# A change to a kernel

A Trainium2 kernel in raw Bass. Each change is traced through the code before it is run; then its result is given, and at the end why.

## The inputs

From the reference program:

~~~python
D_MODEL = 1024
BATCH = 1
SEQ = 1024
DEPTH = 1
D_MIX = D_MODEL
HY_WIDTH = D_MIX // 4
LRU_WIDTH = D_MIX // 4
MLA_HEADS = 8
MLA_V_DIM = (D_MIX - HY_WIDTH - LRU_WIDTH) // MLA_HEADS
MLA_NOPE_DIM = MLA_V_DIM
MLA_ROPE_DIM = MLA_V_DIM // 2
MLA_KV_LORA = 4 * MLA_V_DIM
MLA_Q_LORA = 12 * MLA_V_DIM
ROPE_THETA = 10000.0
Q_BLOCK = 128
HY_ORDER = 2
HY_SHORT_CONV = 3
HY_POS_EMB = 33
HY_FILTER_FFN = 64
HY_FAST_DECAY = 0.3
HY_SLOW_DECAY = 1.5
HY_DECAY_TARGET = 1e-2
LRU_BLOCKS = 4
LRU_BLOCK_WIDTH = LRU_WIDTH // LRU_BLOCKS
LRU_CONV = 4
LRU_C = 8.0
N_EXPERTS = 16
EC_CAPACITY_FACTOR = 2
EXPERT_FF = D_MODEL
EPS = 1e-5
IN_SIZES = [(HY_ORDER + 1) * HY_WIDTH, LRU_WIDTH, LRU_WIDTH, MLA_Q_LORA, MLA_KV_LORA, MLA_ROPE_DIM]
N_IN = sum(IN_SIZES)
IN_SPLITS = [int(v) for v in np.cumsum(IN_SIZES)[:-1]]
kernel_name = "hybrid_hyena_rglru_mla_ecmoe_encoder"
F32 = jnp.float32
~~~

The reference program's inputs, by name, type and shape:

~~~text
x: float32 [1, 1024, 1024]
ln_in_g: float32 [1024]
ln_in_b: float32 [1024]
w_in: float32 [1, 1024, 2336]
hy_conv_w: float32 [1, 3, 768]
hy_conv_b: float32 [1, 768]
hy_ffn_w1: float32 [1, 33, 64]
hy_ffn_b1: float32 [1, 64]
hy_sin_f1: float32 [1, 64]
hy_ffn_w2: float32 [1, 64, 64]
hy_ffn_b2: float32 [1, 64]
hy_sin_f2: float32 [1, 64]
hy_ffn_w3: float32 [1, 64, 1024]
hy_skip: float32 [1, 2, 256]
lru_conv_w: float32 [1, 4, 256]
lru_conv_b: float32 [1, 256]
lru_wa: float32 [1, 2, 4, 64, 64]
lru_ba: float32 [1, 2, 256]
lru_wx: float32 [1, 2, 4, 64, 64]
lru_bx: float32 [1, 2, 256]
lru_lambda: float32 [1, 2, 256]
mla_q_norm_g: float32 [1, 768]
mla_w_uq: float32 [1, 768, 768]
mla_kv_norm_g: float32 [1, 256]
mla_w_ukv: float32 [1, 256, 1024]
group_norm_g: float32 [1, 1024]
w_out: float32 [1, 1024, 1024]
ln_mix_g: float32 [1, 1024]
ln_mix_b: float32 [1, 1024]
router_w: float32 [1, 1024, 16]
exp_w_gate: float32 [1, 16, 1024, 1024]
exp_w_up: float32 [1, 16, 1024, 1024]
exp_w_down: float32 [1, 16, 1024, 1024]
ln_ffn_g: float32 [1, 1024]
ln_ffn_b: float32 [1, 1024]
~~~

## The kernel

This version passes the check below. Parts that the changes do not touch are left out, as marked.

~~~python
import numpy as np
import concourse.bass as bass
from concourse import mybir
from contextlib import ExitStack
F32 = mybir.dt.float32
F32R = mybir.dt.float32r
U32 = mybir.dt.uint32
ALU = mybir.AluOpType
ACT = mybir.ActivationFunctionType
AX = mybir.AxisListType
P = 128
D = 1024
T = 1024
KT = D // P
TT = T // P
HALF = 512
HYW = D // 4
LRW = D // 4
NH, DV, DR = 8, 64, 32
# ... lines 20 to 36 left out
def shape_constants():
# ... lines 38 to 48 left out
    lo, hi = np.log(1e-2) / 1.5, np.log(1e-2) / 0.3
    deltas = np.abs(np.linspace(lo, hi, HYW, dtype=f32))
# ... lines 51 to 69 left out
def encoder(nc, A, out):
    ctx = ExitStack()
    with ctx:
        def sem(name):
            return ctx.enter_context(nc.semaphore(name))
# ... lines 75 to 77 left out
        def mem(at, *dims, p0=0, p1=P):
            n = int(np.prod(dims))
            assert at + n <= WORDS
            return shaped(arena[p0:p1, at:at + n], dims)
# ... lines 82 to 89 left out
        def parts(at, *dims, p1=P):
            n = int(np.prod(dims))
            both = nc.alloc_sbuf_tensor_at(f"split_at_{at}_{dims[-1]}", [P, 2 * n], F32R, offset=ARENA_AT + 4 * at)
            return shaped(both[0:p1, 0:n], dims), shaped(both[0:p1, n:2 * n], dims), shaped(both[0:p1, 0:n].bitcast(F32), dims)
        def bank(b, n=1, p0=0, p1=P):
            return psum[p0:p1, HALF * b:HALF * (b + n)]
        def dram(name, shape):
            return nc.dram_tensor(name, shape, F32, kind="Internal").ap()
        xhat_dram = dram("xhat_scratch", [T, D])
        x1_dram = dram("x1_scratch", [T, D])
        acc_dram = dram("acc_scratch", [T, D])
        ident, ones = mem(0, 128), mem(128, 128)
# ... lines 102 to 126 left out
        xT = mem(9168, KT, T)
# ... lines 128 to 132 left out
        xr_in = mem(46032, 3, D)
# ... lines 134 to 136 left out
        win_w = mem(33744, 3, KT, 256)
# ... lines 138 to 151 left out
        hs = mem(17360, 2, T)
# ... lines 153 to 155 left out
        wq = mem(26576, 6, NH * DV)
        wqr = mem(29648, 6, NH * DR)
        wk, wv = mem(31184, 2, NH * DV), mem(32208, 2, NH * DV)
        cq, ckv = mem(39888, 6, T), mem(46032, 2, T)
        kr = mem(48080, T)
        sq = mem(49104, T)
        yT_hy = mem(50128, 2, T)
        v_at, o_at = mem(9168, TT, NH * DV), mem(27600, TT, NH * DV)
        rot = mem(784, 128)
        qrope, rtmp, rtmp_k = mem(25552, T), mem(52176, T), mem(25552, T)
        q_at = [mem(13264, NH // 2, T, p1=DQ), mem(976, NH // 2, T, p1=DQ)]
        k_at = [mem(19408, NH // 2, T, p1=DV), mem(33744, NH // 2, T, p1=DV)]
        qs = [parts(23504, T, p1=DQ), parts(39888, T, p1=DQ)]
        ks = [parts(37840, T, p1=DQ), parts(41936, T, p1=DQ)]
# ... lines 170 to 181 stand in the diff
        affT = mem(9168, T // 2, p1=NE2)
        WC, WS = 12, 4
        wraw = mem(28624, WC, 4 * HALF)
        wsplit = [parts(12240 + 4096 * i, 4, HALF) for i in range(WS)]
        xe, xeT, hidT = mem(976, 2, D), parts(3024, KT, CAP), parts(7120, KT, CAP)
        sil, hid, ye = mem(5072, 2, HALF), mem(6096, D), mem(9168, 2, D)
        best, idxs = mem(10192, 4, CAP, p1=NE2), mem(10704, CAP, p1=NE2).bitcast(U32)
        pick = mem(10832, 3, NE)
        gff, bff = mem(28624, D), mem(29648, D)
        fin = mem(16336, TT, D)
        fin_rstd = mem(696, TT)
        s_tab, s_par, s_wint, s_fmat = sem("tables_ld"), sem("params_ld"), sem("window_ld"), sem("filter_mats_ld")
        s_x = [sem(f"x_ld{i}") for i in range(3)]
        s_eps, s_parT, s_parc = sem("eps_set"), sem("params_turned"), sem("params_copied")
        s_fmm, s_arg, s_sin, s_f3 = sem("ffn_psum"), sem("sine_arg"), sem("sine_done"), sem("filter_psum")
        s_hw, s_hab = sem("filter_windowed"), sem("filter_folded")
        s_st, s_sd, s_xn, s_xst, s_xp, s_xT = sem("in_stats"), sem("in_root"), sem("in_normed"), sem("xhat_stored"), sem("x_turned"), sem("xT_done")
        s_dft, s_fodd, s_kf = sem("filter_sums_psum"), sem("filter_odd_copied"), sem("spectra_done")
        s_w = [sem(f"w_in_ld{i}") for i in range(3)]
        s_pj, s_pja, s_pjv = sem("proj_psum"), sem("proj_read_act"), sem("proj_read_dve")
        s_ut, s_uta, s_utv = sem("hyena_turned"), sem("hyena_copied_act"), sem("hyena_copied_dve")
        s_dmat = sem("dft_ld")
        s_fold, s_uf, s_yf, s_yfu = sem("folded"), sem("spectrum_psum"), sem("product_done"), sem("product_used")
        s_inv, s_od, s_z = sem("inverse_psum"), sem("odd_copied"), sem("z_done")
        s_hsd, s_hyn, s_hyT, s_hyc = sem("hyena_root"), sem("hyena_normed"), sem("hyena_back_psum"), sem("hyena_out")
        s_zero, s_lw, s_spa, s_spv = sem("zeroed"), sem("lru_w_ld"), sem("softplus_exp"), sem("softplus_done")
# ... lines 208 to 214 stand in the diff
        s_pta, s_ptv, s_pv, s_ov = sem("probsT_act"), sem("probsT_dve"), sem("pv_psum"), sem("o_done")
        s_osd, s_on, s_oT = sem("o_root"), sem("o_normed"), sem("o_turned")
        s_yh, s_yl = sem("mixer_high"), sem("mixer_split")
        s_wo, s_woh, s_wol = [sem(f"w_out_ld{i}") for i in range(2)], sem("w_out_high"), sem("w_out_split")
        s_gb, s_rw, s_gff = sem("gains_ld"), sem("router_w_ld"), sem("ffn_gains_ld")
        s_xh = [sem(f"xhat_ld{i}") for i in range(2)]
        s_res, s_mix, s_mixu, s_mst, s_msd, s_x1 = sem("residual"), sem("mix_psum"), sem("mix_read"), sem("mix_stats"), sem("mix_root"), sem("x1_done")
        s_x1st, s_acst, s_acc = [sem(f"x1_stored{i}") for i in range(2)], [sem(f"acc_stored{i}") for i in range(2)], sem("acc_scaled")
        s_x1p, s_x1ta, s_x1tv, s_lg = sem("x1_turned"), sem("x1T_act"), sem("x1T_dve"), sem("logits")
        s_rm, s_re, s_aff, s_afT = sem("router_max"), sem("router_exp"), sem("affinity"), sem("affinity_turned")
        s_topk, s_idxp, s_idxc = sem("topk_done"), sem("idx_turned"), sem("idx_ready")
        s_wc, s_wcu = [sem(f"expert_w_ld{c}") for c in range(WC)], sem("expert_w_used")
        s_ie, s_xe = sem("expert_idx"), [sem(f"xe_gathered{i}") for i in range(2)]
# ... lines 228 to 246 left out
        def flat(ap3):
            return ap3.rearrange("p a b -> p (a b)")
# ... lines 249 to 256 left out
        N_HY, I_LR, I_LG, I_KV, I_KR, I_CQ = 6, 6, 8, 10, 12, 13
        CHUNKS = [(256 * c, 256) for c in range(5)] + [(KV0, 256), (KR0, DR)] + [(CQ0 + 256 * c, 256) for c in range(3)]
        LAST = [1, 3, 5, 7, 9, 11, 12, 14, 16, 18]
        def chunk_of(i):
            return min(c for c in range(len(CHUNKS)) if LAST[c] >= i)
        def proj_bank(i):
            return 2 * (i % 2) if i < N_HY else 6 if i < I_LG else 4 + 2 * (i % 2)
        def proj_before(i):
            return max([j for j in range(i) if proj_bank(j) == proj_bank(i)], default=None)
        def dve_reads(i):
            return sum(j not in (I_LG, I_LG + 1, I_KR) for j in range(i + 1))
        def act_read(i):
            if i in (I_KV, I_KV + 1):
                return s_sq, i - I_KV + 1
# ... lines 271 to 277 stand in the diff
            return sum(kind != "rope" for kind, _ in HEADS[:u + 1])
        block = ctx.enter_context(nc.Block())
        @block.sync
        def _(sp):
            sp.dma_start(mem(0, 256), A["c_tab"]).then_inc(s_tab, 16)
            for i in range(3):
                sp.dma_start(xr_in[:, i, :], x_tok[:, i, :]).then_inc(s_x[i], 16)
            for at, src in ((C_HYW, A["hy_conv_w"][0].rearrange("k (m p) -> (k m) p", p=P)),
                            (C_HYB, A["hy_conv_b"][0].rearrange("(m p) -> m p", p=P)),
                            (C_LRW, A["lru_conv_w"][0].rearrange("k (m p) -> (k m) p", p=P)),
                            (C_LRB, A["lru_conv_b"][0].rearrange("(m p) -> m p", p=P)),
                            (C_BA, A["lru_ba"][0].rearrange("k (m p) -> (k m) p", p=P)),
                            (C_BX, A["lru_bx"][0].rearrange("k (m p) -> (k m) p", p=P)),
# ... lines 291 to 330 left out
            for dst, name, n_k, d0 in ((wq, "mla_w_uq", 6, 0), (wqr, "mla_w_uq", 6, DV), (wk, "mla_w_ukv", 2, 0), (wv, "mla_w_ukv", 2, DV)):
                w = dst.shape[2] // NH
                for k in range(n_k):
                    src = A[name][0, P * k:P * k + P, :].rearrange("p (h n) -> p h n", h=NH)[:, :, d0:d0 + w]
                    sp.dma_start(dst[:, k, :].rearrange("p (h n) -> p h n", h=NH), src).then_inc(s_mw, 16)
# ... lines 336 to 348 left out
            sp.wait_ge(s_qkl, 4)
            for k in range(KT):
                if k >= 2:
                    sp.wait_ge(s_wol, k - 1)
                sp.dma_start(wout_in[:, k % 2, :], A["w_out"][0, P * k:P * k + P, :]).then_inc(s_wo[k % 2], 16)
            sp.wait_ge(s_pv, NH * TT)
            for dst, src in ((gin, A["ln_in_g"]), (bin_, A["ln_in_b"]), (gmix, A["ln_mix_g"][0]), (bmix, A["ln_mix_b"][0])):
                sp.dma_start(dst, src.partition_broadcast(P)).then_inc(s_gb, 16)
            for i in range(2):
                sp.dma_start(xres[:, i, :], xh_tok[:, i, :]).then_inc(s_xh[i], 16)
# ... lines 359 to 361 left out
                if c < 8:
                    half, kind, k = c // 4, ("exp_w_gate", "exp_w_up")[c % 4 // 2], c % 2
                else:
                    half, kind, k = c % 2, "exp_w_down", (c - 8) // 2
                w = A[kind][0]
                w = w[e] if isinstance(e, int) else w[bass.ds(e, 1)].rearrange("a k n -> (a k) n")
                src = w[HALF * k:HALF * k + HALF, HALF * half:HALF * half + HALF]
                sp.dma_start(wraw[:, c].rearrange("p (k n) -> p k n", k=4), rows(src)).then_inc(s_wc[c], 16)
            load_chunk(0, 0)
            for i in range(TT):
                sp.wait_ge(s_x1, i + 1)
                sp.dma_start(x1_tok[:, i, :], x1t[:, i % 2, :]).then_inc(s_x1st[i % 2], 16)
                if i + 2 < TT:
# ... lines 375 to 386 stand in the diff
                    sp.wait_ge(s_wlo, WC * e + (c + 1 - WC))
                    load_chunk(e, c)
            sp.wait_ge(s_wlo, WC * (NE - 1) + 1)
            for dst, name in ((gff, "ln_ffn_g"), (bff, "ln_ffn_b")):
                sp.dma_start(dst, A[name][0].partition_broadcast(P)).then_inc(s_gff, 16)
            sp.wait_ge(s_sc, 16 * NE)
            for i in range(TT):
                sp.dma_start(fin[:, i, :], acc_tok[:, i, :]).then_inc(s_fx[i], 16)
            for i in range(TT):
                sp.wait_ge(s_fo, i + 1)
                sp.dma_start(out_tok[:, i, :], fin[:, i, :]).then_inc(s_out, 16)
            sp.wait_ge(s_out, 16 * TT)
        @block.gpsimd
        def _(pool):
            link = links(pool, s_pool)
            pool.memset(eps, EPS).then_inc(s_eps, 1)
            for nt in range(8):
# ... lines 404 to 408 left out
                pool.tensor_tensor(hf[:, nt, 1, :], fwd, bwd, ALU.subtract).then_inc(s_hab, 1)
# ... lines 410 to 413 left out
            for i in range(TT):
                res = xres[:, i % 2, :]
# ... lines 416 to 438 left out
            for c in range(WS):
                _, lo, hi = wsplit[c]
                pool.wait_ge(s_whi, c + 1)
                pool.tensor_tensor(flat(lo), wraw[:, c], flat(hi), ALU.subtract).then_inc(s_wlo, 1)
# ... lines 443 to 450 left out
            with pool.Fori(0, (NE - 4) // 4) as group:
                for i in range(2, 6):
                    finish(4 * group + i, i % 4, True)
# ... lines 454 to 460 left out
        def _(act):
# ... lines 462 to 471 left out
            def x_copy(i):
                act.wait_ge(s_xp, i + 1)
                src = bank(4 + 2 * (i % 2), 2)
                for k in range(KT):
# ... lines 476 to 494 left out
            for jt in range(4):
# ... lines 496 to 498 left out
                a(fodd[:, 0, :], bank(4 * (jt % 2) + 1), ACT.Copy).then_inc(s_fodd, 1)
                a(fodd[:, 1, :], bank(4 * (jt % 2) + 3), ACT.Copy).then_inc(s_fodd, 1)
            def hy_copy(m):
                act.wait_ge(s_ut, 2 * m + 1)
                a(g_hy[:, m // 2, :, 0, P * (m % 2):P * (m % 2) + P],
                  bank(4).rearrange("p (i c) -> p i c", i=4), ACT.Copy).then_inc(s_uta, 1)
# ... lines 505 to 514 left out
            def odd_copies(o):
                for i in range(4):
# ... lines 517 to 519 left out
                    a(odd, bank(i)[:, HYW:], ACT.Copy).then_inc(s_od, 1)
# ... lines 521 to 537 left out
            for c in range(2):
                act.wait_ge(s_hyT, c + 1)
                a(yT_hy[:, c, HALF:T], bank(2 * c), ACT.Copy)
                a(yT_hy[:, c, HALF - 1::-1], bank(2 * c + 1), ACT.Copy).then_inc(s_hyc, 1)
# ... lines 542 to 565 left out
            squares(I_KV, 0)
            gates(0)
            squares(I_KV + 1, 1)
            gates(1)
            rms_root(rb, 2, KVL)
            act.wait_ge(s_pj, I_KR + 1)
            act.wait_ge(s_zero, 2)
            a(kr[DV:DQ, :], bank(proj_bank(I_KR), 2, DV, DQ), ACT.Copy).then_inc(s_pja, 1)
            gates(2)
            squares(I_CQ, 2)
            squares(I_CQ + 1, 3)
            gates(3)
            for c in range(2, 6):
# ... lines 579 to 587 stand in the diff
                a(sq, hs[:, c, :], ACT.Square).then_inc(s_sq, 1)
            rms_root(rb_lru, 10, LRW)
            def heads_copy(u):
                act.wait_ge(s_hp, u + 1)
                kind, i = HEADS[u]
                if kind == "rope":
                    if i:
                        act.wait_ge(s_qro, 1)
                    dst, src = qrope, bank(heads_bank(u), 2)
                else:
                    at = (k_at if kind == "key" else q_at)[i // 2]
                    dst, src = at[0:DV, 2 * i % 4, :], bank(heads_bank(u), 2, 0, DV)
                a(dst, src, ACT.Copy).then_inc(s_hpa, 1)
            def head_high(h, part):
                if h >= 2:
                    act.wait_ge(s_qk, TT * (h - 1))
                if part == 0:
                    a(qs[h % 2][0][0:DQ, :], q_at[h // 4][:, h % 4, :], ACT.Copy).then_inc(s_qkh, 1)
                else:
                    a(ks[h % 2][0][0:DV, :], k_at[h // 4][:, h % 4, :], ACT.Copy).then_inc(s_qkh, 1)
            def rotary_high(slot):
                a(ks[slot][0][DV:DQ, :], kr[DV:DQ, :], ACT.Copy).then_inc(s_qkh, 1)
            def probs_copy(n):
                act.wait_ge(s_tr, 2 * n + 1)
                if n >= 2:
                    act.wait_ge(s_pv, n - 1)
                a(pT[:, n % 2, 0:HALF], bank(4), ACT.Copy).then_inc(s_pta, 1)
            for u in range(len(HEADS)):
# ... lines 616 to 623 left out
            act.wait_ge(s_hp, len(HEADS))
            act.wait_ge(s_hpa, len(HEADS))
            act.wait_ge(s_hpv, dve_heads(len(HEADS) - 1))
            act.wait_ge(s_qro, 2)
            for n in range(NH * TT):
                h, qt = divmod(n, TT)
                act.wait_ge(s_nm, n + 1)
                if n >= 2:
                    act.wait_ge(s_tr, 2 * (n - 1))
                a(p_at[:, n % 2, :], bank(2 * (n % 2), 2), ACT.Exp, scale=SCALE, bias=nm[:, n % 2:n % 2 + 1],
                  accum_out=rsum[:, n % 4:n % 4 + 1]).then_inc(s_exp, 1)
                if n >= 1:
                    probs_copy(n - 1)
                if n == 0:
                    rotary_high(1)
                if h + 1 < NH and qt in (1, 3):
                    head_high(h + 1, qt // 2)
                if n in WOUT_AT:
# ... lines 642 to 657 stand in the diff
                if t < TT:
                    act.wait_ge(s_ov, NH * TT - TT + t + 1)
                    link(a(o_sq, o_at[:, t, :], ACT.Square, accum_out=ass[:, t:t + 1]))
                    a(asd[:, t:t + 1], ass[:, t:t + 1], ACT.Sqrt, scale=1.0 / (NH * DV), bias=eps).then_inc(s_osd, 1)
                if t:
                    y_copy(t - 1)
            def router_exp(i):
                act.wait_ge(s_rm, i + 1)
                a(aff[:, i % 4, 32 * (i // 4):32 * (i // 4) + NE], bank(6)[:, NE * (i % 2):NE * (i % 2) + NE], ACT.Exp, bias=rmx[:, i % 2:i % 2 + 1],
                  accum_out=rsm[:, i % 2:i % 2 + 1]).then_inc(s_re, 1)
            for i in range(TT + 2):
                if i < TT:
                    act.wait_ge(s_mst, i + 1)
                    a(sd[:, i % 2:i % 2 + 1], mv[:, i % 2, 1:2], ACT.Sqrt, bias=eps).then_inc(s_msd, 1)
                    act.wait_ge(s_x1, i + 1)
# ... lines 673 to 679 stand in the diff
                if 1 <= i <= TT:
                    act.wait_ge(s_x1p, 2 * i - 1)
                    if i >= 3:
                        act.wait_ge(s_lg, i - 2)
                    a(x1T[(i - 1) % 2][:, 0:HALF], bank(4), ACT.Copy).then_inc(s_x1ta, 1)
                if i >= 2:
                    router_exp(i - 2)
            def high(e, c):
                act.wait_ge(s_wc[c], 16 * e + 16)
                if not (isinstance(e, int) and WC * e + c < WS):
                    act.wait_ge(s_wcu, WC * e + (c + 1 - WS))
                a(flat(wsplit[c % WS][0]), wraw[:, c], ACT.Copy).then_inc(s_whi, 1)
            def turned(dst, b, bank_, event, n, done):
                act.wait_ge(event, n)
                a(flat(dst[0])[:, HALF * b:HALF * b + HALF], bank(bank_), ACT.Copy).then_inc(done, 1)
            def expert(e, slot, first, last):
                for c in range(WC):
                    ahead = c + WS - 1
                    if (ahead < WC or not last) and not (first and slot == 0 and ahead < WS):
                        high(e + ahead // WC, ahead % WC)
                    if c in (1, 5):
                        act.wait_ge(s_wcu, WC * e + (c + 1))
# ... lines 702 to 706 left out
                    if c == 10:
                        act.wait_ge(s_wcu, WC * e + 11)
                        if not first:
                            act.wait_ge(s_sc, 16 * e - 16)
                        a(ye[:, slot, 0:HALF], bank(6), ACT.Copy, scale=gate_e[:, slot:slot + 1]).then_inc(s_yea, 1)
# ... lines 712 to 728 left out
            for i in range(TT):
# ... lines 730 to 733 left out
                a(fin[:, i, :], fin[:, i, :], ACT.Copy, scale=fin_rstd[:, i:i + 1]).then_inc(s_fn, 1)
        @block.tensor
        def _(pe):
            mm = pe.matmul
            def x_turn(i):
# ... lines 739 to 741 left out
                for k in range(KT):
                    ins = pe.transpose(bank(4 + 2 * (i % 2), 2)[:, P * k:P * k + P], xr_in[:, i % 3, P * k:P * k + P], ident)
# ... lines 744 to 748 left out
            pe.transpose(bank(0)[:, 0:N_PAR], prow, ident[0:N_PAR, 0:N_PAR]).then_inc(s_parT, 1)
            pe.transpose(bank(1, p1=FFN)[:, 0:4], frow, ident[0:4, 0:4]).then_inc(s_parT, 1)
# ... lines 751 to 780 left out
            def project(i):
                c = chunk_of(i)
                c0, w = PROJ[i]
                at = c0 - CHUNKS[c][0]
                p0 = DV if i == I_KR else 0
                pe.wait_ge(s_w[c % 3], 16 * (c // 3 + 1))
                before = proj_before(i)
                if before is not None:
                    pe.wait_ge(*act_read(before))
                    pe.wait_ge(s_pjv, dve_reads(before))
                for k in range(KT):
                    for j in range(2):
                        ins = mm(bank(proj_bank(i) + j, 1, p0, p0 + w), win_w[:, c % 3, k, at:at + w], xT[:, k, HALF * j:HALF * j + HALF],
                                 start=(k == 0), stop=(k == KT - 1))
                ins.then_inc(s_pj, 1)
            def hy_turn(m):
                pe.wait_ge(s_pjv, m + 1)
                for half in range(2):
                    if m:
                        pe.wait_ge((s_uta, s_utv)[half], m)
                    for i in range(4):
                        t0 = HALF * half + P * i
                        ins = pe.transpose(bank(4 + half)[:, P * i:P * i + P], u_hy[:, m, t0:t0 + P], ident)
                    ins.then_inc(s_ut, 1)
            pe.wait_ge(s_kf, 16)
            for m in range(N_HY):
                project(m)
# ... lines 808 to 839 left out
            project(I_LR)
            conv(1)
            pe.wait_ge(s_yf, 16)
            for i in range(I_LR + 1, I_KV):
                project(i)
            pe.wait_ge(s_hyn, 1)
            for c in range(2):
                for half in range(2):
                    for i in range(4):
                        ins = pe.transpose(bank(2 * c + half)[:, P * i:P * i + P], zbuf[:, i, half, P * c:P * c + P], ident)
                ins.then_inc(s_hyT, 1)
            def gates(q):
                d, c = divmod(q, 2)
# ... lines 853 to 860 left out
                        ins = mm(bank(g), lruw[:, 4 * d + 2 * g + c, :], xr[:, c, HALF * j:HALF * j + HALF], start=True, stop=True)
                    ins.then_inc(s_gmm, 1)
            def sum_squares(n, first, last):
                if n == 2 or n == 8:
                    pe.wait_ge(s_rsd, 1 if n == 2 else 2)
                pe.wait_ge(s_sq, n + 1)
                for j in range(2):
                    ins = mm(bank(2 + j), ones, sq[:, HALF * j:HALF * j + HALF], start=first, stop=last)
                ins.then_inc(s_ssq, 1)
            project(I_KV)
            gates(0)
            project(I_KV + 1)
            sum_squares(0, True, False)
# ... lines 874 to 879 stand in the diff
            pe.wait_ge(s_gact, 6)
# ... lines 881 to 887 stand in the diff
            gates(3)
            for c in range(2, 6):
                project(I_CQ + c)
                sum_squares(1 + c, False, False)
            sum_squares(7, False, True)
            pe.wait_ge(s_mw, 16 * 16)
            pe.wait_ge(s_rb, 1)
# ... lines 895 to 901 stand in the diff
            sum_squares(8, True, False)
            sum_squares(9, False, True)
            for u, (kind, i) in enumerate(HEADS):
                if u == 0:
                    pe.wait_ge(*act_read(len(PROJ) - 1))
                    pe.wait_ge(s_pjv, dve_reads(len(PROJ) - 1))
                if u >= 2:
                    pe.wait_ge(s_hpa, u - 1)
                    pe.wait_ge(s_hpv, dve_heads(u - 2))
                if kind == "rope" and i == 0:
                    pe.wait_ge(s_rb, 2)
                w, src, n_k = {"key": (wk, ckv, 2), "query": (wq, cq, 6), "rope": (wqr, cq, 6)}[kind]
                for k in range(n_k):
                    for j in range(2):
                        ins = mm(bank(heads_bank(u) + j), w[:, k, P * i:P * i + P], src[:, k, HALF * j:HALF * j + HALF], start=(k == 0), stop=(k == n_k - 1))
                ins.then_inc(s_hp, 1)
                if u and HEADS[u - 1][0] == "rope":
                    r = HEADS[u - 1][1]
                    pe.wait_ge(s_hpa, u)
                    if r:
                        pe.wait_ge(s_qro, r)
                    else:
                        pe.wait_ge(s_rsd, 3)
                    for j in range(2):
                        ins = mm(bank(2 + j), rot, qrope[:, HALF * j:HALF * j + HALF], start=True, stop=True)
                    ins.then_inc(s_krm, 1)
            def scores(n):
# ... lines 929 to 936 stand in the diff
                    pe.wait_ge(s_exp, n - 1)
                q, k = qs[h % 2], ks[h % 2]
                for j in range(2):
                    out_, qc, kc = bank(2 * (n % 2) + j), slice(P * qt, P * qt + P), slice(HALF * j, HALF * j + HALF)
                    mm(out_, q[0][0:DQ, qc], k[0][0:DQ, kc], start=True, stop=False)
                    mm(out_, q[0][0:DQ, qc], k[1][0:DQ, kc], start=False, stop=False)
                    ins = mm(out_, q[1][0:DQ, qc], k[0][0:DQ, kc], start=False, stop=True)
                ins.then_inc(s_qk, 1)
            def probs_turn(n):
                pe.wait_ge(s_exp, n + 1)
                if n == 0:
                    pe.wait_ge(s_hpa, len(HEADS))
                    pe.wait_ge(s_hpv, dve_heads(len(HEADS) - 1))
                for b in range(2):
                    if n:
                        pe.wait_ge((s_pta, s_ptv)[b], n)
                    for k in range(4):
                        ins = pe.transpose(bank(4 + b)[:, P * k:P * k + P], p_at[:, n % 2, HALF * b + P * k:HALF * b + P * k + P], ident)
                    ins.then_inc(s_tr, 1)
            def pv(n):
# ... lines 957 to 960 left out
                    pe.wait_ge(s_ov, n)
                for k in range(KT):
                    ins = mm(bank(7)[:, DV * (n % 2):DV * (n % 2) + DV], pT[:, n % 2, P * k:P * k + P], v_at[:, k, DV * h:DV * h + DV],
                             start=(k == 0), stop=(k == KT - 1))
                ins.then_inc(s_pv, 1)
            scores(0)
            N = NH * TT
            for n in range(N):
                h, qt = divmod(n, TT)
                if n + 1 < N:
                    scores(n + 1)
                probs_turn(n)
# ... lines 973 to 984 stand in the diff
                for b in range(2):
                    if i:
                        pe.wait_ge((s_x1ta, s_x1tv)[b], i)
                    for k in range(4):
                        ins = pe.transpose(bank(4 + b)[:, P * k:P * k + P], x1t[:, i % 2, HALF * b + P * k:HALF * b + P * k + P], ident)
                    ins.then_inc(s_x1p, 1)
            def logits(i):
                pe.wait_ge(s_x1ta, i + 1)
                pe.wait_ge(s_x1tv, i + 1)
                if i == 0:
                    pe.wait_ge(s_rw, 16)
                if i:
                    pe.wait_ge(s_re, i)
                for k in range(KT):
# ... lines 999 to 1008 stand in the diff
                        high, low = y[k][0][:, P * i:P * i + P], y[k][1][:, P * i:P * i + P]
                        for j in range(2):
                            out_, cols = bank(2 * (i % 2) + j), slice(HALF * j, HALF * j + HALF)
                            mm(out_, high, wout[k][0][:, cols], start=(k == 0), stop=False)
                            mm(out_, high, wout[k][1][:, cols], start=False, stop=False)
                            ins = mm(out_, low, wout[k][0][:, cols], start=False, stop=(k == KT - 1))
                    ins.then_inc(s_mix, 1)
                if 1 <= i <= TT:
                    x1_turn(i - 1)
                if 2 <= i <= TT + 1:
                    logits(i - 2)
            pe.wait_ge(s_aff, TT)
            for i in range(4):
                ins = pe.transpose(bank(7, p1=NE2)[:, P * i:P * i + P], aff[:, i, :], ident)
            ins.then_inc(s_afT, 1)
            pe.wait_ge(s_topk, 1)
            for i in range(4):
                ins = pe.transpose(bank(4)[:, NE2 * i:NE2 * i + NE2], best[:, i, :], ident[0:NE2, 0:NE2])
            ins.then_inc(s_idxp, 1)
            def xe_turn(e, slot, b, bank_):
                if b == 0:
                    pe.wait_ge(s_xe[slot], 16 if isinstance(e, int) and e < 2 else 8 * e + (16 if slot == 0 else 8))
                for k in range(4):
                    ins = pe.transpose(bank(bank_)[:, P * k:P * k + P], xe[:, slot, HALF * b + P * k:HALF * b + P * k + P], ident)
                ins.then_inc(s_xep, 1)
            def hid_turn(e, b):
# ... lines 1035 to 1037 left out
                for k in range(4):
                    ins = pe.transpose(bank(4)[:, P * k:P * k + P], hid[:, HALF * b + P * k:HALF * b + P * k + P], ident)
                ins.then_inc(s_ht, 1)
            def expert(e, slot, last):
                zero = isinstance(e, int) and e == 0
                for c in range(WC):
# ... lines 1044 to 1055 left out
                    pe.wait_ge(s_wlo, WC * e + (c + 1))
                    whi, wlo = wsplit[c % WS][0:2]
                    first, last_k = k0 == 0, k0 + 3
                    for k in range(k0, k0 + 4):
                        mm(bank(out_bank), src[0][:, k, :], whi[:, k % 4, :], start=(k == 0), stop=False)
                        mm(bank(out_bank), src[0][:, k, :], wlo[:, k % 4, :], start=False, stop=False)
                        ins = mm(bank(out_bank), src[1][:, k, :], whi[:, k % 4, :], start=False, stop=(k == KT - 1))
# ... lines 1063 to 1085 left out
        def _(v):
            link = links(v, s_dve)
            stt, tt, ts = v.scalar_tensor_tensor, v.tensor_tensor, v.tensor_scalar
            def sine_args(layer):
                for j in range(2):
# ... lines 1091 to 1094 left out
                    link(ts(n, n, MAGIC, None, ALU.subtract))
# ... lines 1096 to 1098 left out
            def stats(x, st_, mv_):
                v.bn_stats(st_[:, 0:6], x[:, 0:HALF])
                link(v.bn_stats(st_[:, 6:12], x[:, HALF:D]))
                return v.bn_aggr(mv_, st_)
            def norm_rows(x, root, inv, mv_):
                link(v.reciprocal(inv, root))
                return ts(x, x, mv_[:, 0:1], inv, ALU.subtract, ALU.mult)
# ... lines 1106 to 1132 left out
            for jt in range(4):
                b0 = 4 * (jt % 2)
                v.wait_ge(s_fodd, 2 * jt + 2)
                for part in range(2):
                    even, oddp = by_order(bank(b0 + 2 * part)), by_order(fodd[:, part, :])
                    tt(kf[:, :, jt, part, :], even, oddp, ALU.add).then_inc(s_kf, 1)
                    if part == 0:
                        tt(kf[:, :, 4 + jt, part, :], even, oddp, ALU.subtract).then_inc(s_kf, 1)
                    else:
                        tt(kf[:, :, 4 + jt, part, :], oddp, even, ALU.subtract).then_inc(s_kf, 1)
# ... lines 1143 to 1146 left out
            for m in range(N_HY):
# ... lines 1148 to 1150 left out
                lo = reverse(m, 1, HALF)
                stt(u[:, 0:HALF], y[:, HALF - 1:T - 1], w0, u[:, 0:HALF], ALU.mult, ALU.add)
                link(stt(lo, y[:, 0:HALF - 1], w0, lo, ALU.mult, ALU.add))
                lo = reverse(m, 0, HALF)
                stt(u[:, 0:HALF - 1], y[:, HALF + 1:], w2, u[:, 0:HALF - 1], ALU.mult, ALU.add)
                stt(lo, y[:, 1:HALF + 1], w2, lo, ALU.mult, ALU.add).then_inc(s_pjv, 1)
# ... lines 1157 to 1166 left out
            def conv(o, z):
                tt(pm[:, 0], z[:, :, 0, :], z[:, :, 1, :], ALU.add)
                tt(pm[:, 1], z[:, :, 0, :], z[:, :, 1, :], ALU.subtract).then_inc(s_fold, 1)
                tt(tsk.rearrange("p i h c -> p (i h) c"), z.rearrange("p i h c -> p (i h) c"),
                   skipb[:, o, :].unsqueeze(1).to_broadcast([P, 8, HYW]), ALU.mult)
                for f in range(8):
# ... lines 1173 to 1185 left out
                    tt(y[:, 0:HYW], t1[:, 0:HYW], t2[:, 0:HYW], ALU.subtract)
# ... lines 1187 to 1189 left out
                for i in range(4):
# ... lines 1191 to 1194 left out
                    link(tt(s[:, 1, :], s[:, 1, :], odd, ALU.subtract))
# ... lines 1196 to 1226 left out
            def scan(q):
                d, c = divmod(q, 2)
# ... lines 1229 to 1235 left out
                if d == 0:
                    v.tensor_tensor_scan(hs[:, c, :], la_, lx_, 0.0, ALU.mult, ALU.add).then_inc(s_lv, 1)
                else:
                    link(v.tensor_tensor_scan(ld[:, ::-1], la_[:, ::-1], lx_[:, ::-1], 0.0, ALU.mult, ALU.add))
                    v.wait_ge(s_lv, 2 * c + 2)
                    tt(hs[:, c, :], hs[:, c, :], ld, ALU.add).then_inc(s_lv, 1)
                    v.wait_ge(s_lv, 2 * q + 2)
                    tt(hs[:, c, :], hs[:, c, :], gelu[:, c, :], ALU.mult).then_inc(s_hsg, 1)
# ... lines 1244 to 1252 left out
            for c in range(2):
                ins = tt(ckv[:, c, :], ckv[:, c, :], rb, ALU.mult)
            ins.then_inc(s_rb, 1)
            v.wait_ge(s_rope, 48)
            v.wait_ge(s_krm, 1)
            tt(rtmp_k[DV:DQ, :], bank(0, 2, DV, DQ), sin_t[DV:DQ, :], ALU.mult)
            link(tt(kr[DV:DQ, :], kr[DV:DQ, :], cos_t[DV:DQ, :], ALU.mult))
            tt(kr[DV:DQ, :], kr[DV:DQ, :], rtmp_k[DV:DQ, :], ALU.add).then_inc(s_kro, 1)
            v.wait_ge(s_kro, 1)
            scan(2)
            for c in range(6):
                latent(I_CQ + c, cq[:, c, :], par[:, C_QG + c:C_QG + c + 1])
                if c == 1:
# ... lines 1266 to 1280 stand in the diff
                v.wait_ge(s_hp, u + 1)
                v.tensor_copy(at[0:DV, (2 * i + 1) % 4, :], bank(heads_bank(u), 2, DV, P)).then_inc(s_hpv, 1)
            def rope(i):
                v.wait_ge(s_krm, 2 + i)
                tt(rtmp, bank(2, 2), sin_t, ALU.mult)
                link(tt(qrope, qrope, cos_t, ALU.mult))
                for h in range(4):
                    rows_ = slice(DR * h, DR * h + DR)
                    ins = tt(q_at[i][DV:DQ, h, :], qrope[rows_, :], rtmp[rows_, :], ALU.add)
                ins.then_inc(s_qro, 1)
            def head_low(h, part):
                v.wait_ge(s_qkh, (1 if h == 0 else 2 * h + 3) + part)
                if part == 0:
                    _, lo, hi = qs[h % 2]
                    tt(lo[0:DQ, :], q_at[h // 4][:, h % 4, :], hi[0:DQ, :], ALU.subtract).then_inc(s_qkl, 1)
                else:
                    _, lo, hi = ks[h % 2]
                    tt(lo[0:DV, :], k_at[h // 4][:, h % 4, :], hi[0:DV, :], ALU.subtract).then_inc(s_qkl, 1)
            def rotary_low(slot):
                v.wait_ge(s_qkh, 3 + slot)
                _, lo, hi = ks[slot]
                tt(lo[DV:DQ, :], kr[DV:DQ, :], hi[DV:DQ, :], ALU.subtract).then_inc(s_qkl, 1)
            for u, (kind, i) in enumerate(HEADS):
                if kind != "rope":
# ... lines 1305 to 1311 stand in the diff
                        ins = tt(hs[:, c, :], hs[:, c, :], rb_lru, ALU.mult)
                    ins.then_inc(s_rb, 1)
                if u == U_HEAD0 + 1:
                    head_low(0, 0)
                    head_low(0, 1)
                    rotary_low(0)
            def row_max(n):
                v.wait_ge(s_qk, n + 1)
                link(v.tensor_reduce(mx[:, n % 2:n % 2 + 1], bank(2 * (n % 2), 2), AX.X, ALU.max))
                ts(nm[:, n % 2:n % 2 + 1], mx[:, n % 2:n % 2 + 1], -SCALE, None, ALU.mult).then_inc(s_nm, 1)
            def probs_copy(n):
                v.wait_ge(s_tr, 2 * n + 2)
                if n >= 2:
                    v.wait_ge(s_pv, n - 1)
                v.tensor_copy(pT[:, n % 2, HALF:], bank(5)).then_inc(s_ptv, 1)
            def output(n):
                h, qt = divmod(n, TT)
                v.wait_ge(s_pv, n + 1)
                link(v.reciprocal(rinv[:, n % 2:n % 2 + 1], rsum[:, n % 4:n % 4 + 1]))
                ts(o_at[:, qt, DV * h:DV * h + DV], bank(7)[:, DV * (n % 2):DV * (n % 2) + DV], rinv[:, n % 2:n % 2 + 1], None, ALU.mult).then_inc(s_ov, 1)
            N = NH * TT
            for n in range(N):
                h, qt = divmod(n, TT)
                row_max(n)
                if n >= 1:
                    probs_copy(n - 1)
                if n >= 2:
                    output(n - 2)
                if n == 0:
                    rotary_low(1)
                if h + 1 < NH and qt in (2, 4):
                    head_low(h + 1, qt // 2 - 1)
                if n in WOUT_AT:
                    k = WOUT_AT.index(n)
# ... lines 1346 to 1366 stand in the diff
                    link(v.reciprocal(ars[:, t:t + 1], asd[:, t:t + 1]))
                    ts(o_at[:, t, :], o_at[:, t, :], ars[:, t:t + 1], None, ALU.mult).then_inc(s_on, 1)
                if t:
                    y_copy(t - 1)
            def router(i):
                b, b1 = i % 2, i % 2 + 1
                lgt = bank(6)[:, NE * b:NE * b + NE]
                v.wait_ge(s_lg, i + 1)
                v.tensor_reduce(rmx[:, b:b1], lgt, AX.X, ALU.max, negate=True).then_inc(s_rm, 1)
                v.wait_ge(s_re, i + 1)
                link(v.reciprocal(rri[:, b:b1], rsm[:, b:b1]))
                e_ = aff[:, i % 4, 32 * (i // 4):32 * (i // 4) + NE]
                ts(e_, e_, rri[:, b:b1], None, ALU.mult).then_inc(s_aff, 1)
            link(v.memset(aff, 0.0))
            for i in range(TT + 2):
                if i < TT:
                    b = i % 2
                    x = x1t[:, b, :]
# ... lines 1385 to 1390 left out
                    stt(x, xres[:, b, :], ALPHA, bank(2 * b, 2), ALU.mult, ALU.add).then_inc(s_mixu, 1)
# ... lines 1392 to 1395 left out
                    link(stt(x, x, mv[:, b, 0:1], gmix, ALU.subtract, ALU.mult))
# ... lines 1397 to 1426 left out
            link(tt(hi_a, lo_i, hi_i, ALU.subtract))
            link(tt(hi_a, hi_a, first, ALU.mult))
            tt(idx_t, hi_a, hi_i, ALU.add).then_inc(s_idxc, 1)
            def low(e, c):
                v.wait_ge(s_whi, WC * e + (c + 1))
                _, lo, hi = wsplit[c % WS]
                tt(flat(lo), wraw[:, c], flat(hi), ALU.subtract).then_inc(s_wlo, 1)
            def turned(dst, b, bank_, high_done, n, done):
                v.wait_ge(high_done, n)
                h = slice(HALF * b, HALF * b + HALF)
                tt(flat(dst[1])[:, h], bank(bank_), flat(dst[2])[:, h], ALU.subtract).then_inc(done, 1)
            def expert(e, slot, first, last):
                for c in range(WC):
                    ahead = c + WS - 1
                    if (ahead < WC or not last) and not (first and slot == 0 and ahead < WS):
                        low(e + ahead // WC, ahead % WC)
                    if c in (3, 7):
                        f = c // 4
                        v.wait_ge(s_sil, 2 * e + f + 1)
                        v.wait_ge(s_wcu, WC * e + (c + 1))
# ... lines 1447 to 1451 left out
                    if c == 11:
                        v.wait_ge(s_wcu, WC * e + WC)
# ... lines 1454 to 1467 left out
            for i in range(TT):
# ... lines 1469 to 1472 left out
                stt(x, x, mv[:, b, 0:1], gff, ALU.subtract, ALU.mult).then_inc(s_fg, 1)
# ... lines 1474 to 1479 left out
def kernel(**inputs):
# ... lines 1481 to 1490 left out
    out = nc.dram_tensor("out_0", (1, T, D), F32, kind="ExternalOutput").ap()
# ... lines 1492 to 1494 left out
~~~

## The check

Each version is built for the chip and then run in the instruction-level simulator with its race detector on. The run must end, and the outputs must be finite and agree with the reference within bounds. A version can fail by a data race, a semaphore race, a deadlock, NaN or inf, wrong values, a read of memory that it has not written, or a refusal by the build. The simulator fills memory that was never written with NaN and refuses most reads of bytes that still belong to an earlier tile.

## Change 1, to the kernel above

~~~diff
--- before.py
+++ after.py
@@ -170,12 +170,12 @@
         pT, p_at = mem(43984, 2, T), mem(46032, 2, T)
         wout_in = mem(48080, 2, D)
         wout = [parts(at, D) for at in (5072, 7120, 13264, 15312, 19408, 21456, 25552, 31696)]
-        y_hy, y_lru = parts(33744, 2, T), parts(46032, 2, T)
+        y_hy, y_lru = parts(33744, 2, T), parts(976, 2, T)
         y_at = [parts(37840, 2, T), parts(41936, 2, T)]
         gin, bin_ = mem(9168, D), mem(10192, D)
         gmix, bmix = mem(11216, D), mem(12240, D)
         o_sq = mem(52176, HALF)
-        xres, x1t = mem(976, 2, D), mem(3024, 2, D)
+        xres, x1t = mem(46032, 2, D), mem(48080, 2, D)
         x1T = [mem(27600, D), mem(52176, D)]
         rw = mem(24528, KT, NE)
         accb = mem(50128, 2, D)
@@ -208,7 +208,7 @@
         s_gmm, s_gact, s_lact, s_lv, s_hsg = sem("gates_psum"), sem("gates_read"), sem("lru_act"), sem("lru_dve"), sem("lru_gated")
         s_sq, s_ssq, s_rsd, s_rb = sem("squares"), sem("squares_summed"), sem("rms_root"), sem("rms_applied")
         s_mw, s_rope, s_krm, s_kro = sem("mla_w_ld"), sem("rope_ld"), sem("kr_partner_psum"), sem("kr_roped")
-        s_vmm, s_va, s_vv = sem("v_psum"), sem("v_copied_act"), sem("v_copied_dve")
+        s_vmm, s_va = sem("v_psum"), sem("v_copied")
         s_hp, s_hpa, s_hpv = sem("heads_psum"), sem("heads_copied_act"), sem("heads_copied_dve")
         s_qro, s_qkh, s_qkl = sem("queries_roped"), sem("head_high"), sem("head_split")
         s_qk, s_nm, s_exp, s_tr = sem("scores_psum"), sem("neg_max"), sem("exp_done"), sem("probs_turned")
@@ -271,7 +271,9 @@
             return (s_sq, i - I_CQ + 3) if i >= I_CQ else (s_pja, min(i, I_KV) + 1)
         HEADS = [("key", i) for i in range(4)] + [("rope", 0), ("query", 0), ("rope", 1), ("query", 1), ("query", 2), ("query", 3)]
         U_HEAD0 = HEADS.index(("query", 0))
+        N_UNIT = NH * TT
         WOUT_AT = [TT * h + qt for h in range(3, 7) for qt in (5, 7)]
+        GROUPS_AT = [N_UNIT - 7, N_UNIT - 5, N_UNIT - 3, N_UNIT - 2]
         def heads_bank(u):
             return 4 + 2 * (u % 2)
         def dve_heads(u):
@@ -375,12 +377,12 @@
                     sp.wait_ge(s_mixu, i + 1)
                     sp.dma_start(xres[:, i % 2, :], xh_tok[:, i + 2, :]).then_inc(s_xh[i % 2], 16)
             sp.wait_ge(s_mix, TT)
-            for c in range(1, 10):
+            for c in range(1, 8):
                 load_chunk(0, c)
             sp.wait_ge(s_lg, TT)
             for i in range(2):
                 sp.wait_ge(s_acst[i], 16 * TT // 2)
-            for c in (10, 11):
+            for c in range(8, WC):
                 load_chunk(0, c)
             with sp.Fori(1, NE) as e:
                 for c in range(WC):
@@ -579,9 +581,9 @@
                 squares(I_CQ + c, 2 + c)
             act.wait_ge(s_rb, 1)
             rms_root(rb, 8, QL)
-            for t in range(0, TT, 2):
+            for t in range(TT):
                 act.wait_ge(s_vmm, t + 1)
-                a(v_at[:, t, :], bank(0), ACT.Copy).then_inc(s_va, 1)
+                a(v_at[:, t, :], bank(t % 2), ACT.Copy).then_inc(s_va, 1)
             for c in range(2):
                 act.wait_ge(s_hsg, c + 1)
                 act.wait_ge(s_ssq, 8 + c)
@@ -642,16 +644,15 @@
                     k = WOUT_AT.index(n)
                     act.wait_ge(s_wo[k % 2], 16 * (k // 2 + 1))
                     a(wout[k][0], wout_in[:, k % 2, :], ACT.Copy, scale=par[:, C_GN + k:C_GN + k + 1]).then_inc(s_woh, 1)
+                if n in GROUPS_AT:
+                    g, c = divmod(GROUPS_AT.index(n), 2)
+                    act.wait_ge(s_qkl, 2 * NH + 2)
+                    act.wait_ge(s_rb, 3)
+                    a((y_hy, y_lru)[g][0][:, c, :], (yT_hy, hs)[g][:, c, :], ACT.Copy).then_inc(s_yh, 1)
             probs_copy(NH * TT - 1)
-            act.wait_ge(s_qkl, 2 * NH + 2)
-            a(flat(y_hy[0]), flat(yT_hy), ACT.Copy).then_inc(s_yh, 1)
-            act.wait_ge(s_pv, NH * TT)
-            act.wait_ge(s_wol, KT)
-            act.wait_ge(s_rb, 3)
-            a(flat(y_lru[0]), flat(hs), ACT.Copy).then_inc(s_yh, 1)
             def y_copy(t):
                 act.wait_ge(s_oT, t + 1)
-                o4 = bank(t % 2).rearrange("p (c t) -> p c t", c=4)
+                o4 = bank(6 + t % 2).rearrange("p (c t) -> p c t", c=4)
                 a(y_at[0][0][:, :, P * t:P * t + P], o4[:, 0:2, :], ACT.Copy)
                 a(y_at[1][0][:, :, P * t:P * t + P], o4[:, 2:4, :], ACT.Copy).then_inc(s_yh, 1)
             for t in range(TT + 1):
@@ -673,7 +674,7 @@
                     if i >= 2:
                         act.wait_ge(s_acst[i % 2], 16 * (i // 2))
                     else:
-                        act.wait_ge(s_yl, 1)
+                        act.wait_ge(s_yl, 2)
                     a(accb[:, i % 2, :], x1t[:, i % 2, :], ACT.Copy, scale=ALPHA).then_inc(s_acc, 1)
                     act.wait_ge(s_acc, i + 1)
                     act.dma_start(acc_tok[:, i, :], accb[:, i % 2, :]).then_inc(s_acst[i % 2], 16)
@@ -874,6 +875,7 @@
             gates(1)
             sum_squares(1, False, True)
             project(I_KR)
+            project(I_CQ)
             gates(2)
             pe.wait_ge(s_rope, 48)
             pe.wait_ge(*act_read(I_KR))
@@ -881,7 +883,6 @@
             for j in range(2):
                 ins = mm(bank(j), rot, kr[:, HALF * j:HALF * j + HALF], start=True, stop=True)
             ins.then_inc(s_krm, 1)
-            project(I_CQ)
             project(I_CQ + 1)
             sum_squares(2, True, False)
             pe.wait_ge(s_kro, 1)
@@ -895,7 +896,7 @@
             pe.wait_ge(s_gact, 8)
             for t in range(TT):
                 if t >= 2:
-                    pe.wait_ge((s_va, s_vv)[t % 2], t // 2)
+                    pe.wait_ge(s_va, t - 1)
                 for k in range(2):
                     ins = mm(bank(t % 2), ckv[:, k, P * t:P * t + P], wv[:, k, :], start=(k == 0), stop=(k == 1))
                 ins.then_inc(s_vmm, 1)
@@ -929,8 +930,7 @@
                 h, qt = divmod(n, TT)
                 if n == 0:
                     pe.wait_ge(s_qro, 2)
-                    pe.wait_ge(s_va, TT // 2)
-                    pe.wait_ge(s_vv, TT // 2)
+                    pe.wait_ge(s_va, TT)
                 if qt == 0:
                     pe.wait_ge(s_qkl, 3 if h == 0 else 2 * h + 4)
                 if n >= 2:
@@ -973,12 +973,12 @@
                 if n:
                     pv(n - 1)
             pv(N - 1)
-            for t in range(TT):
+            def y_turn(t):
                 pe.wait_ge(s_on, t + 1)
                 if t >= 2:
-                    pe.wait_ge(s_yl, t + 1)
+                    pe.wait_ge(s_yl, 4 + t - 1)
                 for c in range(4):
-                    ins = pe.transpose(bank(t % 2)[:, P * c:P * c + P], o_at[:, t, P * c:P * c + P], ident)
+                    ins = pe.transpose(bank(6 + t % 2)[:, P * c:P * c + P], o_at[:, t, P * c:P * c + P], ident)
                 ins.then_inc(s_oT, 1)
             def x1_turn(i):
                 pe.wait_ge(s_x1, i + 1)
@@ -999,10 +999,13 @@
                     ins = mm(bank(6)[:, NE * (i % 2):NE * (i % 2) + NE], x1T[i % 2][:, P * k:P * k + P], rw[:, k, :], start=(k == 0), stop=(k == KT - 1))
                 ins.then_inc(s_lg, 1)
             pe.wait_ge(s_wol, KT)
-            pe.wait_ge(s_yl, TT + 2)
             y = [(group[0][:, c, :], group[1][:, c, :]) for group in (y_hy, y_lru, *y_at) for c in range(2)]
             for i in range(TT + 2):
+                if i < 2:
+                    for t in range(4 * i, 4 * i + 4):
+                        y_turn(t)
                 if i < TT:
+                    pe.wait_ge(s_yl, 4 + i + 1)
                     if i >= 2:
                         pe.wait_ge(s_mixu, i - 1)
                     for k in range(KT):
@@ -1266,15 +1269,9 @@
                     scan(3)
             v.wait_ge(s_rsd, 2)
             link(v.reciprocal(rb, rb))
-            def value_copy(t):
-                v.wait_ge(s_vmm, t + 1)
-                v.tensor_copy(v_at[:, t, :], bank(1)).then_inc(s_vv, 1)
             for c in range(6):
-                if c % 2 == 0:
-                    value_copy(c + 1)
                 ins = tt(cq[:, c, :], cq[:, c, :], rb, ALU.mult)
             ins.then_inc(s_rb, 1)
-            value_copy(TT - 1)
             def heads_copy(u):
                 kind, i = HEADS[u]
                 at = (k_at if kind == "key" else q_at)[i // 2]
@@ -1305,7 +1302,7 @@
                     heads_copy(u)
                 if u and HEADS[u - 1][0] == "rope":
                     rope(HEADS[u - 1][1])
-                if u == 1:
+                if u == len(HEADS) - 2:
                     v.wait_ge(s_rsd, 3)
                     link(v.reciprocal(rb_lru, rb_lru))
                     for c in range(2):
@@ -1346,21 +1343,20 @@
                     _, lo, hi = wout[k]
                     v.wait_ge(s_woh, k + 1)
                     stt(lo, wout_in[:, k % 2, :], par[:, C_GN + k:C_GN + k + 1], hi, ALU.mult, ALU.subtract).then_inc(s_wol, 1)
+                if n in GROUPS_AT:
+                    g, c = divmod(GROUPS_AT.index(n), 2)
+                    _, lo, hi = (y_hy, y_lru)[g]
+                    v.wait_ge(s_yh, 2 * g + c + 1)
+                    tt(lo[:, c, :], (yT_hy, hs)[g][:, c, :], hi[:, c, :], ALU.subtract).then_inc(s_yl, 1)
             probs_copy(N - 1)
             output(N - 2)
             output(N - 1)
-            def mixer_low(group, raw, n):
-                v.wait_ge(s_yh, n)
-                _, lo, hi = group
-                tt(flat(lo), flat(raw), flat(hi), ALU.subtract).then_inc(s_yl, 1)
             def y_copy(t):
-                v.wait_ge(s_yh, t + 3)
-                o4 = bank(t % 2).rearrange("p (c t) -> p c t", c=4)
+                v.wait_ge(s_yh, 4 + t + 1)
+                o4 = bank(6 + t % 2).rearrange("p (c t) -> p c t", c=4)
                 for half, (_, lo, hi) in enumerate(y_at):
                     ins = tt(lo[:, :, P * t:P * t + P], o4[:, 2 * half:2 * half + 2, :], hi[:, :, P * t:P * t + P], ALU.subtract)
                 ins.then_inc(s_yl, 1)
-            mixer_low(y_hy, yT_hy, 1)
-            mixer_low(y_lru, hs, 2)
             for t in range(TT + 1):
                 if t < TT:
                     v.wait_ge(s_osd, t + 1)
~~~

### Trace

1. Hunks in order.
- `y_lru` moves to 976..5072. `xres` moves to 46032..48080 and `x1t` to 48080..50128.
- `s_vv` goes, and `s_va` counts all value copies.
- `N_UNIT` = 64 and `GROUPS_AT` = [57, 59, 61, 62] are new.
- SP loads chunks 1..7 after `s_mix`, and 8..11 after `s_lg` and `s_acst`.
- ACT copies all eight value tiles from bank t%2.
- ACT and DVE split `yT_hy` and `hs` per column group inside the attention loop. `y_copy` uses banks 6 and 7, and the `accb` gate is `s_yl` 2.
- PE moves `project(I_CQ)` before `gates(2)`. `y_turn` is a function using banks 6 and 7, run four at a time, and the mix waits on `s_yl` per tile.
- DVE loses `value_copy`, and scales `hs` at u = 8 instead of 1.

2. Value copies. PE at t = 2 waits `s_va` 1, at t = 7 waits 6: the copy of t-2 from the same bank is done. ACT at t waits `s_vmm` t+1. `scores(0)` waits `s_va` 8, which matches eight increments. No printed line still names `s_vv`, and both banks are covered.

3. `project(13)`. `proj_bank(13)` = 6, and the previous user is 11. Its waits are `act_read(11)` = (`s_sq`, 2) and `s_pjv` at `dve_reads(11)`. ACT reaches `squares(I_KV + 1, 1)` before `gates(2)`. The chunk is number 7 in window slot 1, whose previous chunk ends at projection 9. The krm product uses banks 0 and 1. No printed wait needs `gates(2)` first, so no cycle shows. Part of the DVE latent code is left out.

4. `hs` scaling. HEADS has 10 entries, so `len(HEADS) - 2` = 8 runs once. `s_rsd` 3 comes from ACT before the heads. `s_rb` reaches 3 there, and ACT waits 3 only at n = 57. The address of `rb_lru` is left out, so its longer lifetime cannot be checked; `hs` at 17360..19408 is free of `q_at`, `k_at` and the splits `qs`, `ks` and `wout`.

5. Does `y_lru` at 976..5072 destroy `q_at[1]`, 976..5072? ACT writes it at n = 61 and 62 after `act.wait_ge(s_qkl, 2 * NH + 2)` = 18. The increments are 2 for head 0, one per rotary slot (2), and 14 for heads 1..7, so 18 in all. The last is `head_low(7, 1)` at n = 52, and DVE waited for the ACT high half before it. `y_hy` over `k_at[1]` at 33744..37840 has the same gate. The wait closes both.

6. Group counts. n = 57 gives g, c = 0, 0; 59 gives 0, 1; 61 gives 1, 0; 62 gives 1, 1. DVE waits `s_yh` 1, 2, 3, 4 after ACT increments the same numbers. At n = 57 DVE has already run `row_max(57)` and `probs_copy(56)`, so ACT can reach its copy. There is no cycle. `accb` at 50128..52176 covers `yT_hy`; `s_yl` 2 means both `yT_hy` low halves are done.

7. `y_turn`. At t = 2 PE waits `s_yl` 5, after `y_copy(0)`; at t = 7 it waits 10, after `y_copy(5)`. DVE's wait `s_yh` 4+t+1 makes that also cover ACT's reads. Bank 7 was read by `output(63)`, which precedes every `s_on` increment in DVE's strict FIFO. Mix 0 waits `s_yl` 5, and mix 7 waits 12 = 4 + 8. Tiles 4..7 are turned at i = 1 after mix 0, which needs only tile 0. `logits(0)` takes bank 6 after `s_x1ta` 1, which ACT gives after its whole `y_copy` loop, and after `s_x1tv` 1 from DVE.

8. `xres` over `p_at`, 46032..48080. SP waits `s_pv` 64 before the first two loads, and the last `probs_turn` precedes `pv(63)` on PE. Refills wait `s_mixu`. `x1t` over `wout_in`: DVE writes it after `s_mix`, and PE waited `s_wol` 8 before that mix. Both writes are ordered.

9. Chunk loads over the new places. Chunk c starts at 28624 + 2048c.
- c7 is 42960..45008, inside `y_at`, after `s_mix` 8.
- c8 is 45008..47056, covering the end of `y_at` and half of `xres`.
- c9 is 47056..49104, so it covers `x1t` slot 0 (48080..49104).
- c10 is 49104..51152, covering `x1t` slot 1 (49104..50128) and part of `accb`.

10. Who reads `x1t` last? PE's `x1_turn(7)` is covered by `s_lg` 8. ACT's `accb` copies are covered by `s_acst`. The third reader is a DMA: `sp.dma_start(x1_tok[:, i, :], x1t[:, i % 2, :]).then_inc(s_x1st[i % 2], 16)`. Stores 6 and 7 are the last from the two slots. A slot-reuse wait for store 6 or 7 would need tile 8 or 9, which does not exist. After issuing store 7, SP waits `s_mix` 8, `s_lg` 8 and `s_acst` 64 each, then issues c8..c11. None of these depends on `s_x1st[0]` or `s_x1st[1]` reaching 64. `s_acst` counts stores of `accb`, a different source on ACT's queue.

11. Can the shared SP queue close it? The Trainium skill, "DMA: Bandwidth & Descriptors", says completion is not FIFO per issuing engine, and that the ordering an author has is the completion semaphore. It does say that on one engine's queue a later completion implies an earlier descriptor finished reading, but nothing orders DMAs across the 16 engines. Here c9 writes the bytes that store 6 reads, and c10 the bytes that store 7 reads, with no completion wait between. Before the change `x1t` sat at 3024..5072, outside `wraw`, so the SP loads never touched it.

12. Remaining places. `xe` at 976 now lies on `y_lru`, whose last reads precede `s_mix` 8 and hence the routing. Chunk 0 lies on `o_at` tiles 2..5; its gate would be in omitted lines 359 to 361, so it stays unjudged.

13. Weighing. Counts, banks and group splits close. The unordered pair is the read of `x1t` by x1 stores 6 and 7 against the writes of chunks 9 and 10. It would normally have drained by then, so values should stay right; a detector that follows semaphores should report it, while one that orders DMAs of one queue would let it through. The forecast is a data race, with a pass as the main alternative.

Verdict before the run: it fails with a data race (chance of passing: 36 in 100).

### Result

The version passed the check.

## Why change 1 passed

A near version deadlocked:

~~~text
DeadlockException: Deadlock detected!
simulate(): machine quiescent with 43 timeline(s) still parked — deadlock:
  core 0 I-1479: parked on SemWait { wait: SyncWait { sync_type: semaphore, id: 181, ant_name: Some("o_turned"), wait_mode: sem_ge_imm, wait_value: Some(7), wait_reg: None }, receive_overhead_ns: 8 }
  core 0 I-219: parked on SemWait { wait: SyncWait { sync_type: semaphore, id: 181, ant_name: Some("o_turned"), wait_mode: sem_ge_imm, wait_value: Some(8), wait_reg: None }, receive_overhead_ns: 0 }
[cut]
~~~

From that version to this one:

~~~diff
--- before.py
+++ after.py
@@ -1002,6 +1002,7 @@
             y = [(group[0][:, c, :], group[1][:, c, :]) for group in (y_hy, y_lru, *y_at) for c in range(2)]
             for i in range(TT + 2):
-                for t in range(3 * i, min(3 * i + 3, TT)):
-                    y_turn(t)
+                if i < 2:
+                    for t in range(4 * i, 4 * i + 4):
+                        y_turn(t)
                 if i < TT:
                     pe.wait_ge(s_yl, 4 + i + 1)
~~~

The fragile place is where PE turns the last `o_at` tiles. `x1_turn(0)` runs at i = 1 and begins with `pe.wait_ge(s_x1, i + 1)`. The row it needs starts from DVE's `stt(x, xres[:, b, :], ALPHA, bank(2 * b, 2), ...)`, which DVE reaches only after its loop with `y_copy(t - 1)`. That loop needs all eight ACT high halves, and so `s_oT` 8.

Here `for t in range(4 * i, 4 * i + 4)` under `if i < 2` turns tiles 0..3 at i = 0 and 4..7 at i = 1, all before `x1_turn(0)`. These turns need `s_yl` only up to 10, given by `y_copy(5)`, which stands behind mix 0 alone, and mix 0 needs `s_yl` only up to 5.

The near version turned 0..2, 3..5, then 6 and 7 at i = 2. PE would stop in `x1_turn(0)` with `s_oT` at 6. The message shows waits on `o_turned` for 7 (I-1479) and 8 (I-219). The first is the value that `y_copy(6)` awaits on ACT. ACT runs in order and cannot also stand at `y_copy(7)`, so the wait for 8 probably belongs to another queue, likely SP's before its first chunk load, in lines that are left out. PE's own wait is in the cut part, so its place is likely, but the printed queue order gives it. The rule comes from the code: each queue runs in order, and a wait placed before the work that its own producer needs closes a cycle.

The trace in hindsight. Steps 10, 11 and 13 carried the forecast. Step 11 said "nothing orders DMAs across the 16 engines" without asking which engines touch the same bytes. The x1 stores and chunk loads both cover 128 partitions on SP's queue. The descriptor swizzle in "DMA: Bandwidth & Descriptors" maps each partition of a transfer to 128 partitions to one engine. If a store's reads are split the same way, which the page does not spell out, the store's read and the later load's write of one partition share a ring. That page has descriptors start in order, with an earlier one done reading when a later one completes. Treating this as the likely outcome was open before the run, and step 13 itself named that alternative. Which ordering the detector credited is not shown; the pass does not settle the timing on a chip (not run).

Step 7 counted banks and `s_yl` correctly and noted that tiles 4..7 are turned at i = 1. It never set them against `x1_turn(0)` in the same trip, so the tightest cycle was left unvisited. Step 9 omitted that chunk 9 also covers `xres` slot 1, 47056..48080; the waits on `s_lg` close that.

To carry over. When turns or copies are interleaved into a later loop on one queue, check that every one of them comes before the first wait whose producer must first consume them all. For a DMA overwriting another DMA's source on the same queue, check whether each partition falls to the same engine before calling it a race.
